# Rescheduling of the seven-product block GEMM, its weight prefetch, and the kernel's opening load sequence

A Trainium2 kernel in Tile, reviewed for correctness before it was run.

## The reference

~~~python
import math
import jax, jax.numpy as jnp
from jax import lax
import numpy as np
D_MODEL = 1024
BATCH = 1
SEQ = 256
DEPTH = 2
D_FF = 2816
EPS = 1e-6
Q_BLOCK = 128
NEG_INF = -1e30
MLA_HEADS = 8
MLA_NOPE_DIM = 64
MLA_ROPE_DIM = 32
MLA_V_DIM = 64
MLA_Q_RANK = 256
MLA_KV_RANK = 128
ROPE_BASE = 10000.0
DIFF_HEADS = 8
DIFF_HEAD_DIM = 32
POOL_WINDOWS = (2, 4, 8, 16)
POOL_GROUP = 128
POOL_WIDTH = POOL_GROUP * len(POOL_WINDOWS)
N_BRANCH = 3
BRANCH_WIDTH = 512
DIFF_QK = DIFF_HEADS * 2 * DIFF_HEAD_DIM
DIFF_V = DIFF_HEADS * 2 * DIFF_HEAD_DIM
GATE_WIDTH = N_BRANCH * D_MODEL
IN_SPLITS = (MLA_Q_RANK, MLA_KV_RANK, MLA_ROPE_DIM, DIFF_QK, DIFF_QK, DIFF_V, POOL_WIDTH, GATE_WIDTH)
IN_WIDTH = sum(IN_SPLITS)
kernel_name = "hybrid_mla_diffattn_pool_macaron"
def rmsnorm(x, g):
    xf = x.astype(jnp.float32)
    y = xf * lax.rsqrt(jnp.mean(xf * xf, axis=-1, keepdims=True) + EPS)
    return (y * g.astype(jnp.float32)).astype(x.dtype)
def swiglu(x, w_gate, w_up, w_down):
    return (jax.nn.silu(x @ w_gate) * (x @ w_up)) @ w_down
def rope(x, pos):
    half = x.shape[-1] // 2
    inv_freq = ROPE_BASE ** (-jnp.arange(half, dtype=jnp.float32) / half)
    ang = pos.astype(jnp.float32)[:, :, None, None] * inv_freq
    cos, sin = jnp.cos(ang), jnp.sin(ang)
    xf = x.astype(jnp.float32)
    x1, x2 = xf[..., :half], xf[..., half:]
    return jnp.concatenate([x1 * cos - x2 * sin, x2 * cos + x1 * sin], axis=-1).astype(x.dtype)
def sweep_query_blocks(fn, *qs):
    b, s = qs[0].shape[:2]
    nb = s // Q_BLOCK
    blocked = tuple(jnp.moveaxis(q.reshape((b, nb, Q_BLOCK) + q.shape[2:]), 1, 0) for q in qs)
    starts = jnp.arange(nb, dtype=jnp.int32) * Q_BLOCK
    out = lax.map(lambda a: fn(a[0], *a[1]), (starts, blocked))
    out = jnp.moveaxis(out, 0, 1)
    return out.reshape((b, s) + out.shape[3:])
def causal_mask(start, s):
    q_idx = start + jnp.arange(Q_BLOCK, dtype=jnp.int32)
    k_idx = jnp.arange(s, dtype=jnp.int32)
    return k_idx[None, :] <= q_idx[:, None]
def mla_mixer(c_q, c_kv, k_rope_raw, pos, q_norm, w_uq, kv_norm, w_ukv):
    b, s, _ = c_q.shape
    q = (rmsnorm(c_q, q_norm) @ w_uq).reshape(b, s, MLA_HEADS, MLA_NOPE_DIM + MLA_ROPE_DIM)
    q_nope, q_rope = q[..., :MLA_NOPE_DIM], rope(q[..., MLA_NOPE_DIM:], pos)
    kv = (rmsnorm(c_kv, kv_norm) @ w_ukv).reshape(b, s, MLA_HEADS, MLA_NOPE_DIM + MLA_V_DIM)
    k_nope, v = kv[..., :MLA_NOPE_DIM], kv[..., MLA_NOPE_DIM:]
    k_rope = rope(k_rope_raw[:, :, None, :], pos)[:, :, 0]
    scale = (MLA_NOPE_DIM + MLA_ROPE_DIM) ** -0.5
    def block(start, qn, qr):
        sc = jnp.einsum('bqhd,bkhd->bhqk', qn, k_nope) + jnp.einsum('bqhd,bkd->bhqk', qr, k_rope)
        sc = jnp.where(causal_mask(start, s), sc.astype(jnp.float32) * scale, NEG_INF)
        p = jax.nn.softmax(sc, axis=-1).astype(v.dtype)
        return jnp.einsum('bhqk,bkhd->bqhd', p, v)
    o = sweep_query_blocks(block, q_nope, q_rope)
    return o.reshape(b, s, MLA_HEADS * MLA_V_DIM)
def diff_mixer(q, k, v, pos, lq1, lk1, lq2, lk2, subln, lambda_init):
    b, s, _ = q.shape
    q = q.reshape(b, s, DIFF_HEADS, 2, DIFF_HEAD_DIM)
    k = k.reshape(b, s, DIFF_HEADS, 2, DIFF_HEAD_DIM)
    v = v.reshape(b, s, DIFF_HEADS, 2 * DIFF_HEAD_DIM)
    f32 = jnp.float32
    lam = (jnp.exp(jnp.sum(lq1.astype(f32) * lk1.astype(f32)))
           - jnp.exp(jnp.sum(lq2.astype(f32) * lk2.astype(f32))) + lambda_init)
    slopes = jnp.exp2(-8.0 * jnp.arange(1, DIFF_HEADS + 1, dtype=f32) / DIFF_HEADS)
    scale = DIFF_HEAD_DIM ** -0.5
    def block(start, qb, pb):
        sc = jnp.einsum('bqhmd,bkhmd->bmhqk', qb, k).astype(f32) * scale
        dist = jnp.abs(pb[:, :, None] - pos[:, None, :]).astype(f32)
        sc = sc - slopes[None, None, :, None, None] * dist[:, None, None]
        sc = jnp.where(causal_mask(start, s), sc, NEG_INF)
        p = jax.nn.softmax(sc, axis=-1)
        a = (p[:, 0] - lam * p[:, 1]).astype(v.dtype)
        return jnp.einsum('bhqk,bkhd->bqhd', a, v)
    o = sweep_query_blocks(block, q, pos)
    o = rmsnorm(o, subln) * (1.0 - lambda_init)
    return o.reshape(b, s, DIFF_HEADS * 2 * DIFF_HEAD_DIM)
def pool_mixer(p, pool_w, pool_b, pool_scale):
    b, s, _ = p.shape
    pf = p.astype(jnp.float32)
    cs = jnp.cumsum(pf, axis=1)
    t = jnp.arange(s, dtype=jnp.int32)
    outs = []
    for g, w in enumerate(POOL_WINDOWS):
        sl = slice(g * POOL_GROUP, (g + 1) * POOL_GROUP)
        c = cs[..., sl]
        prev = jnp.pad(c, ((0, 0), (w, 0), (0, 0)))[:, :s]
        cnt = jnp.minimum(t + 1, w).astype(jnp.float32)[None, :, None]
        outs.append((c - prev) / cnt - pf[..., sl])
    pooled = jnp.stack(outs, axis=2).astype(p.dtype)
    y = jnp.einsum('bsgc,gcd->bsgd', pooled, pool_w) + pool_b
    return y.reshape(b, s, POOL_WIDTH) * pool_scale
def setup_inputs(seed: int = 0) -> dict:
    key = jax.random.key(seed)
    ks = iter(jax.random.split(key, 40))
    f32 = jnp.float32
    def dense(shape, fan_in):
        return jax.random.normal(next(ks), shape, f32) * fan_in ** -0.5
    def gain(shape):
        return 1.0 + 0.02 * jax.random.normal(next(ks), shape, f32)
    x = jax.random.normal(next(ks), (BATCH, SEQ, D_MODEL), f32)
    offset = jax.random.randint(next(ks), (BATCH, 1), 0, 1024, dtype=jnp.int32)
    positions = (jnp.arange(SEQ, dtype=jnp.int32)[None, :] + offset).astype(jnp.int32)
    return {
        "x": x,
        "positions": positions,
        "ffn1_norm": gain((DEPTH, D_MODEL)),
        "ffn1_w_gate": dense((DEPTH, D_MODEL, D_FF), D_MODEL),
        "ffn1_w_up": dense((DEPTH, D_MODEL, D_FF), D_MODEL),
        "ffn1_w_down": dense((DEPTH, D_FF, D_MODEL), D_FF),
        "mix_norm": gain((DEPTH, D_MODEL)),
        "w_in": dense((DEPTH, D_MODEL, IN_WIDTH), D_MODEL),
        "mla_q_norm": gain((DEPTH, MLA_Q_RANK)),
        "mla_w_uq": dense((DEPTH, MLA_Q_RANK, MLA_HEADS * (MLA_NOPE_DIM + MLA_ROPE_DIM)), MLA_Q_RANK),
        "mla_kv_norm": gain((DEPTH, MLA_KV_RANK)),
        "mla_w_ukv": dense((DEPTH, MLA_KV_RANK, MLA_HEADS * (MLA_NOPE_DIM + MLA_V_DIM)), MLA_KV_RANK),
        "diff_lambda_q1": 0.1 * jax.random.normal(next(ks), (DEPTH, DIFF_HEAD_DIM), f32),
        "diff_lambda_k1": 0.1 * jax.random.normal(next(ks), (DEPTH, DIFF_HEAD_DIM), f32),
        "diff_lambda_q2": 0.1 * jax.random.normal(next(ks), (DEPTH, DIFF_HEAD_DIM), f32),
        "diff_lambda_k2": 0.1 * jax.random.normal(next(ks), (DEPTH, DIFF_HEAD_DIM), f32),
        "diff_subln": gain((DEPTH, 2 * DIFF_HEAD_DIM)),
        "pool_w": dense((DEPTH, len(POOL_WINDOWS), POOL_GROUP, POOL_GROUP), POOL_GROUP),
        "pool_b": 0.01 * jax.random.normal(next(ks), (DEPTH, len(POOL_WINDOWS), POOL_GROUP), f32),
        "pool_scale": 1.0 + 0.05 * jax.random.normal(next(ks), (DEPTH, POOL_WIDTH), f32),
        "w_branch": dense((DEPTH, N_BRANCH, BRANCH_WIDTH, D_MODEL), BRANCH_WIDTH),
        "w_out": dense((DEPTH, D_MODEL, D_MODEL), D_MODEL),
        "ffn2_norm": gain((DEPTH, D_MODEL)),
        "ffn2_w_gate": dense((DEPTH, D_MODEL, D_FF), D_MODEL),
        "ffn2_w_up": dense((DEPTH, D_MODEL, D_FF), D_MODEL),
        "ffn2_w_down": dense((DEPTH, D_FF, D_MODEL), D_FF),
        "final_norm": gain((D_MODEL,)),
    }
def reference(x, positions, ffn1_norm, ffn1_w_gate, ffn1_w_up, ffn1_w_down, mix_norm, w_in,
              mla_q_norm, mla_w_uq, mla_kv_norm, mla_w_ukv,
              diff_lambda_q1, diff_lambda_k1, diff_lambda_q2, diff_lambda_k2, diff_subln,
              pool_w, pool_b, pool_scale, w_branch, w_out,
              ffn2_norm, ffn2_w_gate, ffn2_w_up, ffn2_w_down, final_norm):
    b, s, d = x.shape
    split_idx = [int(v) for v in np.cumsum(IN_SPLITS)[:-1]]
    h = x
    for l in range(DEPTH):
        h = h + 0.5 * swiglu(rmsnorm(h, ffn1_norm[l]), ffn1_w_gate[l], ffn1_w_up[l], ffn1_w_down[l])
        u = rmsnorm(h, mix_norm[l])
        z = u @ w_in[l]
        c_q, c_kv, k_rope, dq, dk, dv, p_in, z_gate = jnp.split(z, split_idx, axis=-1)
        y_mla = mla_mixer(c_q, c_kv, k_rope, positions,
                          mla_q_norm[l], mla_w_uq[l], mla_kv_norm[l], mla_w_ukv[l])
        lambda_init = 0.8 - 0.6 * math.exp(-0.3 * l)
        y_diff = diff_mixer(dq, dk, dv, positions, diff_lambda_q1[l], diff_lambda_k1[l],
                            diff_lambda_q2[l], diff_lambda_k2[l], diff_subln[l], lambda_init)
        y_pool = pool_mixer(p_in, pool_w[l], pool_b[l], pool_scale[l])
        branches = jnp.stack([y_mla, y_diff, y_pool], axis=2)
        branches = jnp.einsum('bsnc,ncd->bsnd', branches, w_branch[l])
        gates = jax.nn.sigmoid(z_gate.reshape(b, s, N_BRANCH, d))
        merged = jnp.sum(gates * branches, axis=2)
        h = h + merged @ w_out[l]
        h = h + 0.5 * swiglu(rmsnorm(h, ffn2_norm[l]), ffn2_w_gate[l], ffn2_w_up[l], ffn2_w_down[l])
    return rmsnorm(h, final_norm)
_drawn_inputs = setup_inputs
def setup_inputs(seed=0):
    import zlib
    import numpy as np
    out = dict(_drawn_inputs(seed))
    spreads = {}
    factors = {'ffn1_norm': 4.339,
     'mix_norm': 2.69,
     'mla_q_norm': 8.0,
     'mla_kv_norm': 8.0,
     'diff_lambda_q2': 2.763,
     'diff_subln': 5.545,
     'pool_b': 8.0,
     'ffn2_norm': 5.885,
     'final_norm': 2.796}
    for name, (base, spread) in spreads.items():
        noise = np.random.default_rng([zlib.crc32(name.encode()), seed]).standard_normal(out[name].shape)
        drawn = base * np.exp(spread * noise) if base else spread * noise
        out[name] = __import__('jax').numpy.asarray(drawn.astype(out[name].dtype))
    for name, factor in factors.items():
        out[name] = (out[name] * factor).astype(out[name].dtype)
    return out
~~~

## The kernel before

This version passed the check below.

Parts that the change does not touch are left out, as marked.

~~~python
import math
from contextlib import ExitStack
import numpy as np
import concourse.bass as bass
import concourse.tile as tile
from concourse import mybir
from concourse.masks import make_identity
from concourse._compat import with_exitstack
F32 = mybir.dt.float32
F32R = mybir.dt.float32r
I32 = mybir.dt.int32
BF16 = mybir.dt.bfloat16
AF = mybir.ActivationFunctionType
ALU = mybir.AluOpType
AX = mybir.AxisListType
P = 128
D = 1024
S = 256
DEPTH = 2
DFF = 2816
EPS = 1e-6
KD = D // P
KF = DFF // P
NH = 8
ROPE_HALF = 16
MLA_SCALE = 96.0 ** -0.5
DIFF_SCALE = 32.0 ** -0.5
NEG = -1e30
def sevens(layer, pre):
    return (2048,) if (layer, pre) == (0, "ffn1") else (1024, 2048)
C_CQ, C_DQ, C_DK, C_DV, C_P, C_G = 0, 416, 928, 1440, 1952, 2464
SM_F1, SM_MX, SM_F2, SM_QN, SM_KVN, SM_SUB, SM_PB, SM_PS, SM_N = 0, 8, 16, 24, 26, 27, 28, 32, 36
SM_INV = SM_N * DEPTH
SM_RC = SM_INV + ROPE_HALF
SM_DS = SM_RC + 64
SM_SL = SM_DS + 4
SM_W = SM_SL + NH
def plan():
    tiles = []
    def add(name, layer, k, nk, c, nc_):
        tiles.append((name, layer, k, nk, c, nc_))
    def ffn(layer, pre):
        for c in range(0, 2 * DFF, 1024):
            blocks = range(c, min(c + 1024, 2 * DFF), 512)
            order = [(b, k) for k in (0, 4) for b in blocks] if c == 0 else [(b, k) for b in blocks for k in (0, 4)]
            if c // 2 in sevens(layer, pre):
                order = [(c, 0), (c + 512, 0), (c + 512, 4), (c, 4)]
            for b, k in order:
                add(f"{pre}_gu", layer, k, 4, b, 512)
        for half in range(2):
            for k in range(0, KF, 4):
                add(f"{pre}_w_down", layer, k, min(4, KF - k), half * 512, 512)
    for l in range(DEPTH):
        ffn(l, "ffn1")
# ... lines 55 to 73 left out
        ffn(l, "ffn2")
    return tiles
@with_exitstack
def trunk(ctx, tc, x, xt, positions, wall, small, lamrow, fnorm, out):
# ... lines 78 to 82 left out
    const = ctx.enter_context(tc.tile_pool(name="const", bufs=1))
    wp = ctx.enter_context(tc.tile_pool(name="wp", bufs=3))
    s8 = ctx.enter_context(tc.tile_pool(name="s8", bufs=1))
    tp = ctx.enter_context(tc.tile_pool(name="tp", bufs=2))
    sp = ctx.enter_context(tc.tile_pool(name="sp", bufs=4))
    pa = ctx.enter_context(tc.tile_pool(name="pa", bufs=4, space=bass.MemoryType.PSUM))
    pt = ctx.enter_context(tc.tile_pool(name="pt", bufs=3, space=bass.MemoryType.PSUM))
    po = ctx.enter_context(tc.tile_pool(name="po", bufs=1, space=bass.MemoryType.PSUM))
    def acc():
        return pa.tile([P, 512], F32, tag="acc", name="acc")
    def trp():
        return pt.tile([P, 512], F32, tag="tr", name="tr")
    def big(shape, dt, name):
        return s8.tile(shape, dt, tag="s8", name=name, bufs=7)
    def big2(shape, dt, name):
        return s8.tile(shape, dt, tag="y", name=name, bufs=3)
    h = const.tile([P, 2, D], F32, name="h")
    ident = const.tile([P, P], F32, name="ident")
    sm = const.tile([P, SM_W], F32, name="sm")
    mhalf = const.tile([P, 16], F32, name="mhalf")
    nc.scalar.dma_start(out=sm, in_=small)
    xT = s8.tile([P, KD, S], F32, tag="s8", name="xT", bufs=7)
    idle = const.tile([P, 256], BF16, name="idle")
    nc.vector.memset(idle, 0.0)
    ps_idle = trp()
    def idling(n):
        for i in range(n):
            nc.tensor.matmul(ps_idle[:, :256], lhsT=idle[:, :P], rhs=idle, start=True, stop=True)
    idling(24)
    make_identity(nc, ident)
    nc.vector.memset(mhalf, -0.5)
    def col(l, at, n=1):
        return sm[:, l * SM_N + at:l * SM_N + at + n]
    def wsrc(spec):
        _, _, _, nk, _, n = spec
        return wall[offs[spec]:offs[spec] + P * nk * n].rearrange("(p k n) -> p k n", p=P, k=nk)
    RAWS = 5
    latest = [None]
    def wraw(spec):
        latest[0] = spec
        raw = wp.tile([P, spec[3], spec[5]], F32, tag="raw", name="raw", bufs=RAWS)
        nc.sync.dma_start(out=raw, in_=wsrc(spec))
        return raw
    opening = []
    order_of = {t: i for i, t in enumerate(plan())}
    pending_splits = {}
    def wsplit(spec):
        if spec not in pending_splits:
            pending_splits[spec] = wsplit_now(spec)
        return pending_splits.pop(spec)
    def ahead():
        i = order_of[latest[0]] + 1
        if i < len(order_of):
            spec = plan()[i]
            pending_splits[spec] = wsplit_now(spec)
    def wsplit_now(spec):
        latest[0] = spec
        _, _, _, nk, _, n = spec
        raw = wp.tile([P, nk, n], F32, tag="raw", name="raw", bufs=RAWS)
        hi = wp.tile([P, nk, n], F32R, tag="hi", name="hi")
        lo = wp.tile([P, nk, n], F32R, tag="lo", name="lo")
        first = offs[spec] < 6 * P * 2048
        fl = lambda a: a.rearrange("p k n -> p (k n)")
        rawf, hif, lof = fl(raw), fl(hi), fl(lo)
        def split(ks):
            nc.scalar.copy(out=hif[:, ks], in_=rawf[:, ks])
            nc.vector.tensor_tensor(out=lof[:, ks], in0=rawf[:, ks], in1=hif[:, ks].bitcast(F32), op=ALU.subtract)
        if first:
            for k in range(nk):
                nc.sync.dma_start(out=raw[:, k], in_=wsrc(spec)[:, k])
                split(slice(k * n, (k + 1) * n))
                if opening:
                    opening.pop(0)()
            return hi, lo
        nc.sync.dma_start(out=raw, in_=wsrc(spec))
        step = nk * n // (1 if spec[0].startswith("ffn") else 2)
        for k in range(0, nk * n, step):
            split(slice(k, k + step))
        return hi, lo
    def mm3(ps, lh, ll, rh, rl, start, stop):
        nc.tensor.matmul(ps, lhsT=lh, rhs=rh, start=start, stop=False)
        nc.tensor.matmul(ps, lhsT=lh, rhs=rl, start=False, stop=False)
        nc.tensor.matmul(ps, lhsT=ll, rhs=rh, start=False, stop=stop)
    flat = lambda a: a.rearrange("p k n -> p (k n)")
    def parts(x):
        hi = wp.tile([P, 4, 512], F32R, tag="hi", name="hi")
        lo = wp.tile([P, 4, 512], F32R, tag="lo", name="lo")
        nc.scalar.copy(out=flat(hi), in_=flat(x))
        nc.vector.tensor_tensor(out=flat(lo), in0=flat(x), in1=flat(hi).bitcast(F32), op=ALU.subtract)
        return hi, lo
    class Seven:
        def __init__(self, xh, xl):
            self.xh, self.xl = xh, xl
            self.sh = None
        def stream(self, uh, ul):
            uf = big2([P, KD, S], F32, "uf")
            f = lambda a: a.rearrange("p k s -> p (k s)")
            nc.vector.tensor_tensor(out=f(uf), in0=f(uh).bitcast(F32), in1=f(ul).bitcast(F32), op=ALU.add)
            sf = big2([P, 4, 4, P], F32, "sf")
            a = lambda i, j: uf[:, 4 * j:4 * j + 4, i * P:(i + 1) * P]
            for dst, x, y, op in ((0, a(1, 0), a(1, 1), ALU.add), (1, sf[:, 0], a(0, 0), ALU.subtract),
                                  (2, a(0, 0), a(1, 0), ALU.subtract), (3, a(0, 1), sf[:, 1], ALU.subtract)):
                nc.vector.tensor_tensor(out=sf[:, dst], in0=x, in1=y, op=op)
            self.sh = big([P, 4, 4, P], F32R, "sh")
            self.sl = big([P, 4, 4, P], F32R, "sl")
            g = lambda x: x.rearrange("p s k q -> p (s k q)")
            nc.scalar.copy(out=g(self.sh), in_=g(sf))
            nc.vector.tensor_tensor(out=g(self.sl), in0=g(sf), in1=g(self.sh).bitcast(F32), op=ALU.subtract)
        def sums(self, specs):
            s11, s12, s22, self.s21 = specs
            self.b12, self.b11, self.b22 = wraw(s12), wraw(s11), wraw(s22)
            self.t1 = big2([P, 4, 512], F32, "t1")
            self.t2 = big([P, 4, 512], F32, "t2")
            sub = lambda o, x, y: nc.vector.tensor_tensor(out=flat(o), in0=flat(x), in1=flat(y), op=ALU.subtract)
            sub(self.t1, self.b12, self.b11)
            sub(self.t2, self.b22, self.t1)
            sub(self.b12, self.b22, self.b12)
            self.p1 = parts(self.b11)
        def more(self):
            self.b21 = wraw(self.s21)
            self.p5 = parts(self.t1)
        def product(self, ps, s, w, onto=False):
            for k in range(4):
                if isinstance(s, tuple):
                    tk = slice(s[0] * P, (s[0] + 1) * P)
                    xh, xl = self.xh(4 * s[1] + k)[:, tk], self.xl(4 * s[1] + k)[:, tk]
                else:
                    xh, xl = self.sh[:, s, k], self.sl[:, s, k]
                wh, wl = w[0][:, k, :], w[1][:, k, :]
                for n, (x, y) in enumerate(((xh, wh), (xh, wl), (xl, wh))):
                    nc.tensor.matmul(ps, lhsT=x, rhs=y, start=not onto and k == 0 and n == 0, stop=k == 3 and n == 2,
                                     skip_group_check=onto)
        def run(self, between):
            add = lambda o, x, y: nc.vector.tensor_tensor(out=o, in0=x, in1=y, op=ALU.add)
            tile_ = lambda name: tp.tile([P, 512], F32, tag="U", name=name, bufs=4)
            a = acc()
            self.product(a, (0, 0), self.p1)
            m1 = tile_("m1")
            nc.scalar.copy(out=m1, in_=a)
            p6 = parts(self.t2)
            d = acc()
            self.product(d, 0, self.p5)
            m5 = tile_("m5")
            nc.scalar.copy(out=m5, in_=d)
            nc.vector.tensor_tensor(out=flat(self.t1), in0=flat(self.b21), in1=flat(self.t2), op=ALU.subtract)
            between()
            p7 = parts(self.b12)
            b = acc()
            self.product(b, 1, p6)
            p2 = parts(self.b21)
            add(m1, b, m1)
            c = acc()
            self.product(c, 2, p7)
            p3 = parts(self.b22)
            u3 = tile_("u3")
            add(u3, c, m1)
            self.product(a, (0, 1), p2, True)
            p4 = parts(self.t1)
            add(m5, u3, m5)
            self.product(d, 3, p3, True)
            self.product(c, (1, 1), p4, True)
            ahead()
            c12 = tile_("c12")
            add(c12, d, m1)
            add(m1, c, m1)
            return (a, c12), (m1, m5)
    def gemm_tokens(specs, xh, xl, n, before=None, tail=1, early=None):
        ps = [acc(), acc()]
        last = specs[-1][2] + specs[-1][3] - 1
        parts = [[s] for s in specs[:-tail]] + [specs[-tail:]]
        for part in parts:
            w = [(s[2] + j, hi[:, j, :], lo[:, j, :]) for s in part for hi, lo in (wsplit(s),) for j in range(s[3])]
            if before and part is parts[-1]:
                before()
            if early and part is parts[0]:
                early()
            order = [(k, wh, wl, t) for k, wh, wl in w for t in range(2)]
            if part is parts[-1]:
                order.sort(key=lambda o: o[3])
            for k, wh, wl, t in order:
                tk = slice(t * P, (t + 1) * P)
                mm3(ps[t][:, :n], xh(k)[:, tk], xl(k)[:, tk], wh, wl, k == 0, k == last)
        return ps
    def rsqrt_mean(dst, src, n):
        nc.vector.tensor_scalar(out=dst, in0=src, scalar1=1.0 / n, scalar2=EPS, op0=ALU.mult, op1=ALU.add)
        nc.gpsimd.tensor_tensor(out=dst, in0=dst, in1=mhalf[:, :dst.shape[1]], op=ALU.pow)
    class Norm:
        def __init__(self, l, at):
            self.l, self.at = l, at
            self.hi = big([P, KD, S], F32R, "uhi")
            self.lo = big([P, KD, S], F32R, "ulo")
            self.ss = sp.tile([P, 2, 2], F32, tag="ss", name="ss", bufs=2)
        def half(self, n):
            for j in range(2):
                ps = trp()
                for i in range(2):
                    k = n * 4 + j * 2 + i
                    for t in range(2):
                        nc.tensor.transpose(
                            out=ps[:, (i * 2 + t) * P:(i * 2 + t + 1) * P],
                            in_=h[:, t, k * P:(k + 1) * P], identity=ident)
                for i in range(2):
                    k = n * 4 + j * 2 + i
                    g = col(self.l, self.at + k)
                    src = ps[:, i * S:(i + 1) * S]
                    nc.scalar.activation(out=self.hi[:, k, :], in_=src, func=AF.Identity, scale=g)
# ... lines 289 to 291 left out
            self.squares(n)
        def first(self, k):
            g = col(self.l, self.at + k)
            nc.sync.dma_start(out=xT[:, k, :], in_=xt[k * P:(k + 1) * P])
            nc.vector.tensor_scalar(out=self.hi[:, k, :], in0=xT[:, k, :], scalar1=g, scalar2=None, op0=ALU.mult)
            nc.vector.scalar_tensor_tensor(out=self.lo[:, k, :], in0=xT[:, k, :], scalar=g,
                                           in1=self.hi[:, k, :].bitcast(F32), op0=ALU.mult, op1=ALU.subtract)
        def squares(self, n):
            for t in range(2):
                sq = tp.tile([P, 512], F32, tag="C", name="sq")
                nc.scalar.activation(out=sq, in_=h[:, t, n * 512:(n + 1) * 512], func=AF.Square,
                                     accum_out=self.ss[:, n, t:t + 1])
        def factor(self):
            self.r = sp.tile([P, 2], F32, tag="r", name="r", bufs=2)
            nc.vector.tensor_tensor(out=self.r, in0=self.ss[:, 0, :], in1=self.ss[:, 1, :], op=ALU.add)
            rsqrt_mean(self.r, self.r, D)
        def row(self):
            dg = tp.tile([P, 2, P], F32, tag="C", name="dg")
            for t in range(2):
                nc.vector.tensor_scalar(out=dg[:, t, :], in0=ident, scalar1=self.r[:, t:t + 1], scalar2=None, op0=ALU.mult)
            prb = trp()
            nc.tensor.matmul(prb[:, :S], lhsT=ones, rhs=dg.rearrange("p t q -> p (t q)"), start=True, stop=True)
            rb = tp.tile([P, S], F32, tag="rb", name="rb", bufs=1)
            nc.vector.tensor_copy(out=rb, in_=prb[:, :S])
            return rb
        def xh(self, k):
            return self.hi[:, k, :]
        def xl(self, k):
            return self.lo[:, k, :]
    def split_evac(hi, lo, src, scale=None):
        if scale is None:
# ... lines 323 to 328 left out
    def ffn(l, pre, u, following, midway=None):
        ghi, glo = [], []
        opened = bool(opening)
        def turned(c, g):
            for j in range(0, g[0].shape[1] // P, 2):
# ... lines 334 to 339 left out
                if k % 8 == 0:
                    ghi.append(big([P, 8, S], F32R, "ghi"))
                    glo.append(big2([P, 8, S], F32R, "glo"))
                split_evac(ghi[k // 8][:, k % 8:k % 8 + 2, :].rearrange("p k s -> p (k s)"),
                           glo[k // 8][:, k % 8:k % 8 + 2, :].rearrange("p k s -> p (k s)"), ptr)
        pending = None
        for c in range(0, DFF, 512):
            n = min(512, DFF - c)
            if c == 1024 and midway:
                midway(g[0][:, :2])
            spec = lambda b, k: (f"{pre}_gu", l, k, 4, b, 512)
            if c == 0:
                ps = [[b() for _ in range(2)] for b in (acc, trp)]
                for k0 in (0, 4):
                    for m in range(2):
                        wh, wl = wsplit(spec(m * 512, k0))
                        for k in range(4):
                            for t in range(2):
                                tk = slice(t * P, (t + 1) * P)
                                mm3(ps[m][t], u.xh(k0 + k)[:, tk], u.xl(k0 + k)[:, tk], wh[:, k, :], wl[:, k, :],
                                    k0 + k == 0, k0 + k == KD - 1)
                if opened:
                    u.squares(0)
                    u.squares(1)
                u.factor()
                seven = Seven(u.xh, u.xl)
                if sevens(l, pre)[0] == 1024:
                    seven.stream(u.hi, u.lo)
            elif c in sevens(l, pre):
                rows = seven.run(lambda: turned(*pending))
                ps = [[rows[t][m] for t in range(2)] for m in range(2)]
            elif n == 512:
                ps = []
                for m in range(2):
                    ps.append(gemm_tokens([spec(2 * c + m * 512, k) for k in (0, 4)], u.xh, u.xl, 512))
                    if m == 0:
                        turned(*pending)
                        if c == 512 and not seven.sh:
                            seven.stream(u.hi, u.lo)
                    elif c + 512 in sevens(l, pre):
                        at = 2 * c + 1024
                        seven.sums([spec(at, 0), spec(at + 512, 0), spec(at + 512, 4), spec(at, 4)])
            else:
                both = gemm_tokens([spec(2 * c, k) for k in (0, 4)], u.xh, u.xl, 512, lambda: turned(*pending))
                ps = [[b[:, m * n:(m + 1) * n] for b in both] for m in range(2)]
            if c + 512 in sevens(l, pre):
                seven.more()
            elif c not in sevens(l, pre):
                ahead()
            g = []
            for t in range(2):
                r = u.r[:, t:t + 1]
                sg = tp.tile([P, n], F32, tag="B", name="sg")
                nc.scalar.activation(out=sg, in_=ps[0][t], func=AF.Silu, scale=r)
                gt = tp.tile([P, n], F32, tag="A", name="g", bufs=4)
                nc.vector.scalar_tensor_tensor(out=gt, in0=ps[1][t], scalar=r, in1=sg, op0=ALU.mult, op1=ALU.mult)
                g.append(gt)
            pending = c, g
        nxt = following() if following else None
        for half in range(2):
            pd = gemm_tokens([(f"{pre}_w_down", l, k, min(4, KF - k), half * 512, 512) for k in range(0, KF, 4)],
                             lambda k: ghi[k // 8][:, k % 8, :], lambda k: glo[k // 8][:, k % 8, :], 512,
                             tail=1 if nxt else 2, early=(lambda: turned(*pending)) if half == 0 else None)
            for t in range(2):
                hs = h[:, t, half * 512:(half + 1) * 512]
                nc.vector.scalar_tensor_tensor(out=hs, in0=pd[t], scalar=0.5, in1=hs, op0=ALU.mult, op1=ALU.add)
            if nxt:
                nxt.half(half)
            elif l == DEPTH - 1 and pre == "ffn2":
                last_half(half)
        return nxt
    cosk = const.tile([P, 2, ROPE_HALF], F32, name="cosk")
    sink = const.tile([P, 2, ROPE_HALF], F32, name="sink")
    cosq = const.tile([P, 2, ROPE_HALF], F32, name="cosq")
    sinq = const.tile([P, 2, ROPE_HALF], F32, name="sinq")
    mask = const.tile([P, S], F32, name="mask")
    ndist = const.tile([P, 2, S], F32, name="ndist")
    neglam = const.tile([P, DEPTH], F32, name="neglam")
    subc = const.tile([P, DEPTH], F32, name="subc")
    groups = [(0, range(p, NH, 2), P) for p in range(2)]
    groups += [(1, range(p + 4 * j, p + 4 * j + 4, 2), S) for j in range(2) for p in range(2)]
    def tables(after):
        pi = sp.tile([P, 2], I32, tag="pi", name="pi", bufs=1)
        pr = tp.tile([P, S], I32, tag="C", name="pr")
# ... lines 424 to 428 left out
        ci = sp.tile([P, 2, 2], I32, tag="ci", name="ci", bufs=1)
        cf = sp.tile([P, 2, 2], F32, tag="cf", name="cf", bufs=1)
        ri = tp.tile([P, 2, S], I32, tag="C", name="ri")
        rf = tp.tile([P, 2, S], F32, tag="B", name="rf")
# ... lines 433 to 449 left out
        pf = sp.tile([P, 2], F32, tag="pf", name="pf", bufs=1)
        nc.vector.tensor_copy(out=pf, in_=pi)
        ang = sp.tile([P, 2, ROPE_HALF], F32, tag="ang", name="ang", bufs=1)
        kk = sp.tile([P, 2, ROPE_HALF], F32, tag="kk", name="kk", bufs=1)
# ... lines 454 to 472 left out
        lr = tp.tile([P, DEPTH, 4, 32], F32, tag="C", name="lr")
        nc.scalar.dma_start(out=lr.rearrange("p l f d -> p (l f d)"), in_=lamrow.broadcast_to([P, DEPTH * P]))
        lpr = tp.tile([P, DEPTH, 2, 32], F32, tag="C", name="lpr")
        nc.vector.tensor_tensor(out=lpr, in0=lr[:, :, 0::2, :], in1=lr[:, :, 1::2, :], op=ALU.mult)
        le = sp.tile([P, DEPTH, 2], F32, tag="le", name="le", bufs=1)
# ... lines 478 to 484 left out
    def rope(eng, dst1, dst2, x1, x2, cos, sin, shape, out_shape=None):
        tmp = [sp.tile(shape, F32, tag="rt", name="rt", bufs=4) for _ in range(4)]
# ... lines 487 to 493 left out
    def mixing(l, u, following):
        wi = lambda c, n: [("w_in", l, k, 4, c, n) for k in (0, 4)]
        ps = gemm_tokens(wi(C_CQ, 416), u.xh, u.xl, 416)
        u.factor()
        rb = u.row()
        sq2 = sp.tile([P, 2, 2], F32, tag="sq2", name="sq2", bufs=2)
        r2 = sp.tile([P, 2], F32, tag="r2", name="r2", bufs=2)
        nc.vector.tensor_tensor(out=r2, in0=u.r, in1=u.r, op=ALU.mult)
        for t in range(2):
            for i, (a, b) in enumerate(((0, 256), (256, 384))):
                sq = tp.tile([P, 512], F32, tag="C", name="sq")
# ... lines 505 to 512 left out
        for t in range(2):
            nc.vector.tensor_scalar(out=sq2[:, t, :], in0=sq2[:, t, :], scalar1=u.r[:, t:t + 1], scalar2=None, op0=ALU.mult)
            c = tp.tile([P, 512], F32, tag="B", name="c")
            nc.vector.tensor_scalar(out=c[:, :256], in0=ps[t][:, :256], scalar1=sq2[:, t, 0:1], scalar2=None, op0=ALU.mult)
            nc.vector.tensor_scalar(out=c[:, 256:384], in0=ps[t][:, 256:384], scalar1=sq2[:, t, 1:2], scalar2=None, op0=ALU.mult)
            kr = sp.tile([P, 32], F32, tag="kr", name="kr", bufs=2)
# ... lines 519 to 522 left out
        cTh = tp.tile([P, 3, S], F32R, tag="cTh", name="cTh", bufs=1)
        cTl = tp.tile([P, 3, S], F32R, tag="cTl", name="cTl", bufs=1)
# ... lines 525 to 532 left out
        def gemm_dims(c, evac):
            w = [wsplit(spec) for spec in wi(c, 512)]
            for j in range(2):
                ps = acc()
                for i in range(2):
                    m = j * 2 + i
                    for k in range(KD):
                        wh, wl = w[k // 4]
                        mm3(ps[:, i * S:(i + 1) * S], wh[:, k % 4, m * P:(m + 1) * P], wl[:, k % 4, m * P:(m + 1) * P],
                            u.xh(k), u.xl(k), k == 0, k == KD - 1)
                evac(j, ps.rearrange("p (i s) -> p i s", i=2))
        def scaled(dst, const_):
            def evac(j, ps):
                for i in range(2):
                    nc.vector.scalar_tensor_tensor(out=dst[:, j * 2 + i, :], in0=ps[:, i, :], scalar=const_(j * 2 + i), in1=rb,
                                                   op0=ALU.mult, op1=ALU.mult)
            return evac
        yT = {}
        gemm_dims(C_P, scaled(pT, lambda j: 1.0))
        for j in range(2):
            ptr = trp()
# ... lines 554 to 557 left out
            for i in range(2):
# ... lines 559 to 561 left out
                else:
                    for e, copy in enumerate((nc.scalar.copy, nc.vector.tensor_copy)):
                        copy(out=k8[64:96, 4 * e:4 * e + 4, :],
                             in_=src[64:96].rearrange("p (o s) -> p o s", o=1).broadcast_to([32, 4, S]))
        gemm_dims(C_DQ, scaled(dqT, lambda j: sm[:, SM_DS + j:SM_DS + j + 1]))
        qns = []
        uqh, uql = wsplit(("mla_w_uq", l, 0, 2, 0, 768))
        for t in range(2):
            cb = cosq[:, t:t + 1, :].broadcast_to([P, 4, 16])
            sb = sinq[:, t:t + 1, :].broadcast_to([P, 4, 16])
            for j in range(2):
                ps = acc()
                for k in range(2):
                    tk, cs_ = slice(t * P, (t + 1) * P), slice(j * 384, (j + 1) * 384)
                    mm3(ps[:, :384], cTh[:, k, tk], cTl[:, k, tk], uqh[:, k, cs_], uql[:, k, cs_], k == 0, k == 1)
                psv = ps[:, :384].rearrange("p (h d) -> p h d", d=96)
                qn = tp.tile([P, 4, 96], F32, tag="qn", name="qn", bufs=4)
                qns.append((t, j, qn))
                qr = sp.tile([P, 4, 32], F32, tag="qr", name="qr", bufs=2)
# ... lines 581 to 584 left out
        for j in range(4):
            ps = acc()
            for i in range(2):
                m = j * 2 + i
                cs_ = slice(m * 64, (m + 1) * 64)
                mm3(ps[:64, i * S:(i + 1) * S], kvh[:, 0, cs_], kvl[:, 0, cs_], cTh[:, 2, :], cTl[:, 2, :], True, True)
            nc.vector.tensor_copy(out=kT[:64, 2 * j:2 * j + 2, :].rearrange("p i s -> p (i s)"), in_=ps[:64])
        for t in range(2):
            ps = acc()
            tk = slice(t * P, (t + 1) * P)
            mm3(ps, cTh[:, 2, tk], cTl[:, 2, tk], kvh[:, 0, 512:], kvl[:, 0, 512:], True, True)
            nc.scalar.copy(out=v8[:, 0, t, :], in_=ps)
        for t, j, qn in qns:
# ... lines 598 to 602 left out
        def scores_mla(g):
            qt, hds, nk = groups[g]
            ps = trp()
            for i, hd in enumerate(hds):
                nc.tensor.matmul(ps[:, i * nk:(i + 1) * nk], lhsT=qT[:, hd, qt * P:(qt + 1) * P], rhs=kT[:, hd, :nk],
                                 start=True, stop=True)
            return ps
        def scores_diff(g):
            qt, hds, nk = groups[g]
            ps = [trp(), trp()]
            for i, hd in enumerate(hds):
                for m in range(2):
                    a = ((hd % 2) * 2 + m) * 32
                    nc.tensor.matmul(ps[m][:, i * nk:(i + 1) * nk], lhsT=dqT[a:a + 32, hd // 2, qt * P:(qt + 1) * P],
                                     rhs=dkT[a:a + 32, hd // 2, :nk], start=True, stop=True)
            return ps
        def softmax(g, ps, bias, sums, slope):
            qt, hds, nk = groups[g]
            nh = len(hds)
            e = tp.tile([P, 512], F32, tag="A", name="e", bufs=4)
            mx = sp.tile([P, 4], F32, tag="mx", name="mx")
# ... lines 624 to 630 left out
            for i, hd in enumerate(hds):
                sl = slice(i * nk, (i + 1) * nk)
                nc.scalar.activation(out=e[:, sl], in_=e[:, sl], func=AF.Exp, bias=mx[:, i:i + 1],
                                     scale=-(2.0 ** -(hd + 1)) if slope else -1.0, accum_out=sums[:, i:i + 1])
            return e
        def attend(g, e, v, o):
            qt, hds, nk = groups[g]
# ... lines 638 to 640 left out
            eT = tp.tile([P, 512], F32, tag="C", name="eT")
# ... lines 642 to 648 left out
        def heads(ap):
            return ap.rearrange("p (h d) -> p h d", h=NH)
        def over64(ap):
            return ap.rearrange("p (h o) -> p h o", o=1).broadcast_to([P, NH, 64])
        def finish(branch, qt, o1, scale):
            y = yT[branch]
# ... lines 655 to 659 left out
        def normalised(o, sums):
            rs = sp.tile([P, NH], F32, tag="rs", name="rs")
            nc.vector.reciprocal(out=rs, in_=sums)
            o1 = tp.tile([P, 512], F32, tag="B", name="o1")
            nc.vector.tensor_tensor(out=heads(o1), in0=heads(o), in1=over64(rs), op=ALU.mult)
            return o1
        yT[0] = big2([P, 2, 4, S], F32R, "y0")
        late = []
        for qt in range(2):
            o = po.tile([P, 512], F32, tag="o", name="o")
            sums = sp.tile([P, NH], F32, tag="sum", name="sums")
            for g in range(6):
# ... lines 672 to 674 left out
                hs = slice(hds[0], hds[-1] + 1, 2)
                e = softmax(g, scores_mla(g), mask[:, S - nk:], sums[:, hs], False)
                attend(g, e, v8[:, 0], o)
            late.append((0, qt, normalised(o, sums), None))
            if qt == 1:
                finish(*late.pop(0))
        gemm_dims(C_DK, scaled(dkT, lambda j: 1.0))
        ps = gemm_tokens(wi(C_DV, 512), u.xh, u.xl, 512)
        for t in range(2):
# ... lines 684 to 702 left out
        for j in range(2):
            ps = acc()
            for i in range(2):
                g = 2 * j + i
                nc.tensor.matmul(ps[:, i * S:(i + 1) * S], lhsT=pw[:, g, :], rhs=pT[:, g, :], start=True, stop=True)
            y = tp.tile([P, 2, S], F32, tag="C", name="yp")
            for i in range(2):
# ... lines 710 to 714 left out
        for qt in range(2):
            o = po.tile([P, 512], F32, tag="o", name="o")
            s0 = sp.tile([P, NH], F32, tag="sum", name="s0")
            s1 = sp.tile([P, NH], F32, tag="sum1", name="s1", bufs=2)
            for g in range(6):
# ... lines 720 to 724 left out
                sc = scores_diff(g)
                e0 = softmax(g, sc[0], bs, s0[:, sl2], True)
                e1 = softmax(g, sc[1], bs, s1[:, sl2], True)
                cf = sp.tile([P, 4], F32, tag="cfd", name="cfd")
                nc.vector.reciprocal(out=cf[:, :nh], in_=s1[:, sl2])
# ... lines 730 to 737 left out
            sq = tp.tile([P, 512], F32, tag="C", name="sq")
            nc.vector.tensor_tensor(out=sq, in0=o1, in1=o1, op=ALU.mult)
            hs = sp.tile([P, NH], F32, tag="hs", name="hs")
# ... lines 741 to 746 left out
        rh = sp.tile([P, 2], F32, tag="rh", name="rh", bufs=2)
# ... lines 748 to 766 left out
        for half in range(2):
            for n, i in enumerate((2, 0, 1)):
                while n == 2 and late:
                    finish(*late.pop(0))
                ps = gemm_tokens([(f"w_branch{i}", l, 0, 4, half * 512, 512)],
                                 lambda k: yT[i][:, 0, k, :], lambda k: yT[i][:, 1, k, :], 512)
                if half and n == 0:
                    merged(0)
                for t in range(2):
# ... lines 776 to 779 left out
                    else:
                        tmp = tp.tile([P, 512], F32, tag="C", name="tmp")
# ... lines 782 to 784 left out
        for half in range(2):
            ps = gemm_tokens([("w_out", l, k, 4, half * 512, 512) for k in (0, 4)],
                             lambda k: mT[k // 4][:, 0, k % 4, :], lambda k: mT[k // 4][:, 1, k % 4, :], 512,
                             (lambda: merged(1)) if half == 0 else None)
            for t in range(2):
                hs = h[:, t, half * 512:(half + 1) * 512]
                nc.vector.tensor_tensor(out=hs, in0=ps[t], in1=hs, op=ALU.add)
            nxt.half(half)
        return nxt
    ones = const.tile([P, P], F32, name="ones")
    nc.vector.memset(ones, 1.0)
    hf = {}
    def last_half(n):
        if n == 0:
            hf["fn"] = big([P, D], F32, "fn")
            nc.scalar.dma_start(out=hf["fn"], in_=fnorm.broadcast_to([P, D]))
            hf["ss"] = sp.tile([P, 2, 2], F32, tag="ss", name="ss", bufs=2)
            hf["o"] = big([P, 2, D], F32, "of")
            hf["r"] = sp.tile([P, 2], F32, tag="r", name="r", bufs=2)
        ss, o, r = hf["ss"], hf["o"], hf["r"]
        ns = slice(n * 512, (n + 1) * 512)
        for t in range(2):
            sq = tp.tile([P, 512], F32, tag="C", name="sq")
            nc.scalar.activation(out=sq, in_=h[:, t, ns], func=AF.Square, accum_out=ss[:, n, t:t + 1])
            rt, s_ = r[:, t:t + 1], ss[:, n, t:t + 1]
            nc.vector.tensor_tensor(out=o[:, t, ns], in0=h[:, t, ns], in1=hf["fn"][:, ns], op=ALU.mult)
            if n == 0:
                nc.vector.tensor_scalar(out=rt, in0=s_, scalar1=1.0 / D, scalar2=EPS, op0=ALU.mult, op1=ALU.add)
                continue
            nc.vector.scalar_tensor_tensor(out=rt, in0=s_, scalar=1.0 / D, in1=rt, op0=ALU.mult, op1=ALU.add)
            nc.gpsimd.tensor_tensor(out=rt, in0=rt, in1=mhalf[:, :1], op=ALU.pow)
            nc.vector.tensor_scalar(out=o[:, t, :512], in0=o[:, t, :512], scalar1=rt, scalar2=None, op0=ALU.mult)
            nc.sync.dma_start(out=out[t * P:(t + 1) * P, :512], in_=o[:, t, :512])
            nc.scalar.activation(out=o[:, t, 512:], in_=o[:, t, 512:], func=AF.Identity, scale=rt)
            nc.scalar.dma_start(out=out[t * P:(t + 1) * P, 512:], in_=o[:, t, 512:])
    u = Norm(0, SM_F1)
    u.first(0)
    opening += [lambda k=k: u.first(k) for k in range(1, KD)] + [lambda: None] * 5
    opening += [lambda t=t, n=n: nc.sync.dma_start(out=h[:, t, n * 512:(n + 1) * 512],
                                                   in_=x[t * P:(t + 1) * P, n * 512:(n + 1) * 512])
                for n in range(2) for t in range(2)]
    for l in range(DEPTH):
        u = ffn(l, "ffn1", u, lambda: Norm(l, SM_MX), tables if l == 0 else None)
        u = mixing(l, u, lambda: Norm(l, SM_F2))
        u = ffn(l, "ffn2", u, (lambda: Norm(l + 1, SM_F1)) if l + 1 < DEPTH else None)
def packed_weights(inputs):
    arrays = {k: inputs[k] for k in ("ffn1_w_down", "w_in", "mla_w_uq", "w_out", "ffn2_w_down")}
    for pre in ("ffn1", "ffn2"):
        w = [inputs[f"{pre}_w_{n}"] for n in ("gate", "up")]
        arrays[f"{pre}_gu"] = np.concatenate([m[:, :, c:c + 512] for c in range(0, DFF, 512) for m in w], axis=2)
    ukv = inputs["mla_w_ukv"].reshape(DEPTH, P, NH, 2, 64)
    arrays["ukv"] = ukv.transpose(0, 1, 3, 2, 4).reshape(DEPTH, P, 1024)
    arrays["pool"] = inputs["pool_w"].reshape(DEPTH, 4 * P, P)
    for i in range(3):
        arrays[f"w_branch{i}"] = inputs["w_branch"][:, i]
    parts = []
    for name, l, k, nk, c, n in plan():
        block = arrays[name][l, k * P:(k + nk) * P, c:c + n]
        parts.append(block.reshape(nk, P, n).transpose(1, 0, 2).reshape(-1))
    return np.concatenate(parts)
def packed_small(inputs):
    small = np.zeros((P, SM_W), np.float32)
    for l in range(DEPTH):
        b = l * SM_N
        for at, name in ((SM_F1, "ffn1_norm"), (SM_MX, "mix_norm"), (SM_F2, "ffn2_norm"), (SM_QN, "mla_q_norm"),
                         (SM_KVN, "mla_kv_norm"), (SM_PB, "pool_b"), (SM_PS, "pool_scale")):
            v = inputs[name][l].reshape(-1, P)
            small[:, b + at:b + at + v.shape[0]] = v.T
        small[:64, b + SM_SUB] = inputs["diff_subln"][l]
        small[64:, b + SM_SUB] = inputs["diff_subln"][l]
    small[:, SM_INV:SM_INV + ROPE_HALF] = np.float32(10000.0) ** (-np.arange(ROPE_HALF, dtype=np.float32) / ROPE_HALF)
# ... lines 856 to 859 left out
    for g in range(4):
        small[:, SM_RC + g * 16:SM_RC + (g + 1) * 16] = np.float32(1) / np.minimum(np.arange(16) + 1, 2 << g).astype(np.float32)
    return small
def kernel(**inputs):
    import concourse.bacc as bacc
# ... lines 865 to 876 left out
    aps = [nc.dram_tensor(k, a.shape, mybir.dt.from_np(a.dtype), kind="ExternalInput").ap() for k, a in arrays.items()]
    out = nc.dram_tensor("out", (S, D), F32, kind="ExternalOutput").ap()
    with tile.TileContext(nc) as tc:
        trunk(tc, *aps, out)
    r = run_bass_kernel_spmd(nc, [arrays], core_ids=[0])
    return r.results[0]["out"].reshape(1, S, D)
~~~

## The change

The change issues the three raw weight loads and the weight differences for a seven-product (Winograd) chunk before the preceding chunk's GEMMs, so they overlap matmul work. Inside `run` the seven products are reordered so that `a` and `d` get their second product sooner. The opening queue is also shifted: the second weight slice goes ahead of the second activation slice, and the residual input loads are pushed later to leave early DMA time to weights.

~~~diff
--- before.py
+++ after.py
@@ -196,10 +196,10 @@
             sub = lambda o, x, y: nc.vector.tensor_tensor(out=flat(o), in0=flat(x), in1=flat(y), op=ALU.subtract)
             sub(self.t1, self.b12, self.b11)
             sub(self.t2, self.b22, self.t1)
             sub(self.b12, self.b22, self.b12)
+        def more(self):
             self.p1 = parts(self.b11)
-        def more(self):
             self.b21 = wraw(self.s21)
             self.p5 = parts(self.t1)
         def product(self, ps, s, w, onto=False):
             for k in range(4):
@@ -218,35 +218,35 @@
             a = acc()
             self.product(a, (0, 0), self.p1)
             m1 = tile_("m1")
             nc.scalar.copy(out=m1, in_=a)
-            p6 = parts(self.t2)
+            p2 = parts(self.b21)
             d = acc()
             self.product(d, 0, self.p5)
             m5 = tile_("m5")
             nc.scalar.copy(out=m5, in_=d)
+            between()
+            p6 = parts(self.t2)
+            self.product(a, (0, 1), p2, True)
             nc.vector.tensor_tensor(out=flat(self.t1), in0=flat(self.b21), in1=flat(self.t2), op=ALU.subtract)
-            between()
-            p7 = parts(self.b12)
+            p3 = parts(self.b22)
             b = acc()
             self.product(b, 1, p6)
-            p2 = parts(self.b21)
+            u2 = tile_("u2")
+            add(u2, b, m1)
+            p4 = parts(self.t1)
+            self.product(d, 3, p3, True)
+            p7 = parts(self.b12)
+            c = acc()
+            self.product(c, (1, 1), p4)
+            add(u2, d, u2)
+            self.product(b, 2, p7, True)
+            ahead()
+            c21 = tile_("c21")
             add(m1, b, m1)
-            c = acc()
-            self.product(c, 2, p7)
-            p3 = parts(self.b22)
-            u3 = tile_("u3")
-            add(u3, c, m1)
-            self.product(a, (0, 1), p2, True)
-            p4 = parts(self.t1)
-            add(m5, u3, m5)
-            self.product(d, 3, p3, True)
-            self.product(c, (1, 1), p4, True)
-            ahead()
-            c12 = tile_("c12")
-            add(c12, d, m1)
-            add(m1, c, m1)
-            return (a, c12), (m1, m5)
+            add(m5, m1, m5)
+            add(c21, c, m1)
+            return (a, u2), (c21, m5)
     def gemm_tokens(specs, xh, xl, n, before=None, tail=1, early=None):
         ps = [acc(), acc()]
         last = specs[-1][2] + specs[-1][3] - 1
         parts = [[s] for s in specs[:-tail]] + [specs[-tail:]]
@@ -369,17 +369,19 @@
                 rows = seven.run(lambda: turned(*pending))
                 ps = [[rows[t][m] for t in range(2)] for m in range(2)]
             elif n == 512:
                 ps = []
+                if c + 512 in sevens(l, pre):
+                    at = 2 * c + 1024
+                    last = latest[0]
+                    seven.sums([spec(at, 0), spec(at + 512, 0), spec(at + 512, 4), spec(at, 4)])
+                    latest[0] = last
                 for m in range(2):
                     ps.append(gemm_tokens([spec(2 * c + m * 512, k) for k in (0, 4)], u.xh, u.xl, 512))
                     if m == 0:
                         turned(*pending)
                         if c == 512 and not seven.sh:
                             seven.stream(u.hi, u.lo)
-                    elif c + 512 in sevens(l, pre):
-                        at = 2 * c + 1024
-                        seven.sums([spec(at, 0), spec(at + 512, 0), spec(at + 512, 4), spec(at, 4)])
             else:
                 both = gemm_tokens([spec(2 * c, k) for k in (0, 4)], u.xh, u.xl, 512, lambda: turned(*pending))
                 ps = [[b[:, m * n:(m + 1) * n] for b in both] for m in range(2)]
             if c + 512 in sevens(l, pre):
@@ -818,9 +820,9 @@
             nc.scalar.activation(out=o[:, t, 512:], in_=o[:, t, 512:], func=AF.Identity, scale=rt)
             nc.scalar.dma_start(out=out[t * P:(t + 1) * P, 512:], in_=o[:, t, 512:])
     u = Norm(0, SM_F1)
     u.first(0)
-    opening += [lambda k=k: u.first(k) for k in range(1, KD)] + [lambda: None] * 5
+    opening += [lambda: None] + [lambda k=k: u.first(k) for k in range(1, KD)] + [lambda: None] * 7
     opening += [lambda t=t, n=n: nc.sync.dma_start(out=h[:, t, n * 512:(n + 1) * 512],
                                                    in_=x[t * P:(t + 1) * P, n * 512:(n + 1) * 512])
                 for n in range(2) for t in range(2)]
     for l in range(DEPTH):
~~~

## The check

The check is the build for the chip, then a run in the instruction-level simulator with its race detector on. The run must end, and the outputs must be finite and agree with the reference within bounds. The ways it can end:

A. it passes
B. a data race: two accesses to the same memory (SBUF, PSUM or DRAM) that nothing orders, a PSUM bank conflict among them
C. a semaphore race: a wait that different increments can meet, or an increment or clear that is not ordered with a wait and can change what the wait sees
D. deadlock or hang: instructions wait on each other for ever, whether the build finds the cycle, the simulator stops, or the run times out
E. NaN or inf turns up in an output or on the way
F. wrong values: finite, but they differ from the reference by more than the check allows
G. a read of memory that was never written or still holds another tile's data, or an access out of bounds
H. the build refuses the kernel: no space, an operand or instruction that the hardware rules do not allow, or a check of the builder such as low-precision accumulation
I. the chip stops the program with an error

## The review, before the run

**Least trusted: the opening queue.** `opening` is drained only by `if opening: opening.pop(0)()` in `wsplit_now`, once per k slice of a "first" spec.

The `c == 0` branch of the first `ffn` makes four `wsplit` calls with `nk = 4`, which is exactly 16 pops. Directly after those loops, still inside that branch, come `u.squares(0)` and `u.squares(1)`, which read all four quarters of `h`. The `ahead()` that splits the fifth spec is traced only later, at the end of the chunk.

- Old queue: 7 `first` calls + 5 empty + 4 loads of `h` = 16. The `h` loads sat at indices 12 to 15, so all four preceded `squares`.
- New queue: 1 empty + 7 `first` + 7 empty + 4 loads = 19. Index 15 is the load for `n=0, t=0`. Indices 16, 17 and 18 are `(n=0,t=1)`, `(n=1,t=0)` and `(n=1,t=1)`. They are popped only in the fifth spec, after `squares`.

So the `AF.Square` activation on `h[:, 1, 0:512]` is traced before any instruction writes those bytes. The two activations on `h[:, :, 512:]` follow in the same state.

No other visible line fills `h` before this point: it is a `const` tile, and `first` loads `xT`, not `h`. Dependency tracking follows program order, so the later DMA is made to wait for the read rather than the reverse. The access is ordered but uninitialised, hence not a race.

The simulator's fill is NaN. If nothing stopped the read, it would flow through `accum_out=self.ss`, `factor()` and `u.r` into every gate and up value, and then into the output.

**`first(k)` before its matmuls:** spec 0 pops the empty entry and `first(1..3)`; spec 1 pops `first(4..7)`. `xh(0..3)` and `xh(4..7)` are traced before use. Safe.

**`raw` slots (5):** `b12`, `b11` and `b22` are now held through the previous chunk's GEMMs. Each `wsplit` adds one raw tile that dies at its split. `more()` adds `b21` after the last read of `b11`, so as the third held tile. Peak is 4 in program order; no deadlock.

**`hi`/`lo` slots (3):** `p1` moved to `more()`, after the GEMM splits are dead. In `run` the live pairs are p1/p5, p5/p2, p2/p6, p6/p3, p3/p4, p4/p7, then the prefetch. It fits.

**`y` slots (3):** `t1` is now first written before the turned `glo`. At `c == 1536` the live tiles are `glo0`, `t1`, `glo1`: 3, as before. `glo2` comes after `t1` dies.

**`s8` slots (7):** the peak is `uhi`, `ulo`, `sh`, `sl`, `ghi0`, `t2`, `ghi1`, exactly 7. `ghi2` follows the last use of `sh`, `sl` and `t2`.

**`U` slots (4):** `m1`, `m5`, `u2`, `c21`. **`acc` banks (4):** `a`, `d`, `b`, `c`. Both fit.

**PSUM accumulation:** `a`, `d` and `b` are opened with `start`, evacuated, then continued with `start=False`. The Trainium skill's "PSUM — Partial Sum Buffer" page states that a matmul without the first flag adds where the written bit is set. Nothing clears those banks between the two products, since the transposes use `tr` banks.

**Algebra:** `u2 = P6+P1`, then `d = P5+P3` gives C12. `b = P6+P7` makes `m1` U3; `m5 = U3+P5` is C22. `c21 = U3 + A22·(B21−T2)` is C21; `a = P1+P2` is C11. The returned rows match `rows[t][m]`. `p5` reads `t1` before it is overwritten and `p4` after; `p6` and the new `t1` both read `t2` intact.

**Prefetch cursor:** `latest[0] = last` is restored, later GEMMs and `more()` set it again, and the `ahead()` in `run` continues from `s21`, the plan's last spec of that chunk. Sources are addressed by `offs[spec]`, so load order is harmless.

The remaining doubt is how the failure is reported: as a read of never-written `h`, or as the NaN it produces.

A 3%, B 1%, C 1%, D 3%, E 37%, F 2%, G 51%, H 1%, I 1%.

Forecast: G.

## The result

The version read memory that it had not written, or went out of bounds.

~~~text
RuntimeError: Attempt to read data for sbuf tensor h_79 (id: 6) accessed memory that's uninitialized
~~~

## The repair

A later version passed the same check. Against the failing version:

~~~diff
--- before.py
+++ after.py
@@ -815,19 +815,19 @@
                 continue
             nc.vector.scalar_tensor_tensor(out=rt, in0=s_, scalar=1.0 / D, in1=rt, op0=ALU.mult, op1=ALU.add)
             nc.gpsimd.tensor_tensor(out=rt, in0=rt, in1=mhalf[:, :1], op=ALU.pow)
             nc.vector.tensor_scalar(out=o[:, t, :512], in0=o[:, t, :512], scalar1=rt, scalar2=None, op0=ALU.mult)
             nc.sync.dma_start(out=out[t * P:(t + 1) * P, :512], in_=o[:, t, :512])
             nc.scalar.activation(out=o[:, t, 512:], in_=o[:, t, 512:], func=AF.Identity, scale=rt)
             nc.scalar.dma_start(out=out[t * P:(t + 1) * P, 512:], in_=o[:, t, 512:])
     u = Norm(0, SM_F1)
     u.first(0)
-    opening += [lambda: None] + [lambda k=k: u.first(k) for k in range(1, KD)] + [lambda: None] * 7
+    opening += [lambda: None] + [lambda k=k: u.first(k) for k in range(1, KD)] + [lambda: None] * 4
     opening += [lambda t=t, n=n: nc.sync.dma_start(out=h[:, t, n * 512:(n + 1) * 512],
                                                    in_=x[t * P:(t + 1) * P, n * 512:(n + 1) * 512])
                 for n in range(2) for t in range(2)]
     for l in range(DEPTH):
         u = ffn(l, "ffn1", u, lambda: Norm(l, SM_MX), tables if l == 0 else None)
         u = mixing(l, u, lambda: Norm(l, SM_F2))
         u = ffn(l, "ffn2", u, (lambda: Norm(l + 1, SM_F1)) if l + 1 < DEPTH else None)
 def packed_weights(inputs):
     arrays = {k: inputs[k] for k in ("ffn1_w_down", "w_in", "mla_w_uq", "w_out", "ffn2_w_down")}
~~~

## Why

**The fault** is the length of the `opening` queue:

`opening += [lambda: None] + [lambda k=k: u.first(k) for k in range(1, KD)] + [lambda: None] * 7`

The four loads of `h` are appended behind it. The queue shrinks in one printed place, `if opening: opening.pop(0)()` in `wsplit_now`, once per `k` slice of a spec for which `first` holds. One such spec is `P * 4 * 512 = P * 2048` elements, so `offs[spec] < 6 * P * 2048` covers the first six specs.

The `c == 0` branch of the first `ffn` makes four `wsplit` calls: two values of `k0` times two of `m`. Each has `nk = 4`, so the branch makes 16 pops, indices 0 to 15. Then, in the same branch:

- `if opened:`
- `u.squares(0)`
- `u.squares(1)`

Before the change the queue held 7 + 5 + 4 = 16 entries, with the `h` loads at indices 12 to 15. All four quarters of `h` were loaded before `squares`.

After the change it held 1 + 7 + 7 + 4 = 19, with the loads at 15 to 18. Only index 15, `(n=0, t=0)`, was popped in time. The other three waited for the fifth spec, which `ahead()` traces later in the `c == 0` chunk, after `squares`.

`squares(0)` reads `h[:, 0, :512]`, which is written, and `h[:, 1, :512]`, which is not. `squares(1)` reads both halves of `h[:, :, 512:]`, neither written. Dependencies follow the traced order, so the later DMA must wait for the read; nothing makes the read wait for the DMA. The simulator stopped at such a read: `sbuf tensor h_79 (id: 6) accessed memory that's uninitialized`.

**The repair** changes `[lambda: None] * 7` to `[lambda: None] * 4`. The queue is now 1 + 7 + 4 + 4 = 16, and the loads are back at indices 12 to 15, ahead of `squares` in traced order. This cures the fault: the sums of squares are taken over loaded data, and the ordinary write-then-read dependency holds. It does not merely silence the check. It keeps the leading empty entry, so `first(1)` to `first(7)` still run one pop later than originally, and each still precedes the matmuls that use it.

**Not involved:** the repair leaves the rest of the change as it was. The reordered products in `run`, the move of `self.p1 = parts(self.b11)` into `more`, the earlier `seven.sums(...)` call and the restored `latest[0] = last` are all in the version that passed.

**Not settled:** the message does not name the instruction or the range of `h`, so which of the three unwritten quarters was hit first is open. Some lines are left out above. That none of them writes `h` earlier is inferred, and the message agrees with it.

## On a chip

Yes, harm would be expected on a chip (not run). By the code, three of the four `AF.Square` activations would sum whatever bytes `h` held before its loads, so `u.r` and every gate and up value of the first FFN would be scaled wrongly, and the DMA that arrives afterwards would not undo it. What SBUF holds at that point is not shown, so finite wrong values and NaN are both possible.

## The review in hindsight

The forecast was right, and the count of pops against queue entries decided it: "exactly 16 pops" set against "1 empty + 7 `first` + 7 empty + 4 loads = 19". From this the review named the three late loads by index and the reads in `squares` that precede them. It also explained why the case is not a race: the read comes first in traced order, so the later DMA is ordered behind it.

It found the reordering in `run`, the slot counts, the accumulator banks and the prefetch cursor safe. The repaired version, which keeps all of these and passes, bears that out.

The remaining uncertainty was over the form of the report, with 37% on NaN against 51% on the unwritten read. The run reported the read itself, before any NaN was seen further on.

## What to carry to other kernels

Where side work is queued and popped once per step of another loop, the queue's padding is part of correctness. After any change to it, count the pops made before each consumer and compare them with the index of the entry that feeds that consumer. Automatic dependency tracking orders accesses as traced, so a load traced after its reader is made to wait for that reader and cannot supply it.
